# Transformer layer: state-space branch, two-kind attention, gated merge, feed-forward, 512 tokens

A Trainium2 kernel in Tile, and a series of changes to it. Each change is traced through the code, then its result is given.

The kernel walks through weight steps in which TensorE multiplies weights and activations that are each held as a rounded high part and a remainder, three matmuls per product. Between and inside these steps `run_fill` issues queued work: the state-space scan, attention scores, transposes and values, and the merge that rescales the two attention kinds by their row statistics. ScalarE and VectorE empty the PSUM banks, which are handed out in rings, and SBUF homes named `big` and `gat` are reused once their earlier tile has its last reader. The gated branches are then mixed, projected, normalized, passed through the feed-forward part and normalized again. Dependences are tracked through tile accesses in program order, so the step numbers given to `at_step` decide what each read sees.

## The inputs

The reference program's inputs, by name, type and shape:

~~~text
x: float32 [1, 512, 1024]
w_in: float32 [1, 1024, 7168]
b_gate: float32 [1, 2, 1024]
w_attn_br: float32 [1, 512, 1024]
w_ssm_br: float32 [1, 512, 1024]
w_out: float32 [1, 1024, 1024]
ssm_a_re: float32 [1, 32, 64]
ssm_a_im: float32 [1, 32, 64]
ssm_log_dt: float32 [1, 32]
ssm_b_re: float32 [1, 32, 64, 16]
ssm_b_im: float32 [1, 32, 64, 16]
ssm_c_re: float32 [1, 32, 16, 64]
ssm_c_im: float32 [1, 32, 16, 64]
ssm_d: float32 [1, 512]
w_glu: float32 [1, 512, 1024]
ln1_g: float32 [1, 1024]
ln1_b: float32 [1, 1024]
w_ff_gate: float32 [1, 1024, 2816]
w_ff_up: float32 [1, 1024, 2816]
w_ff_down: float32 [1, 2816, 1024]
ln2_g: float32 [1, 1024]
ln2_b: float32 [1, 1024]
~~~

## The kernel

This version passes the check below. Parts that the changes do not touch are left out, as marked.

~~~python
import math
from collections import deque
from contextlib import ExitStack
import numpy as np
import concourse.bass as bass
import concourse.tile as tile
from concourse import mybir
F32 = mybir.dt.float32
F32R = mybir.dt.float32r
I32 = mybir.dt.int32
AF = mybir.ActivationFunctionType
ALU = mybir.AluOpType
P = 128
S = 512
D = 1024
KT = D // P
NTT = S // P
DFF = 2816
NFF = DFF // P
NH = 8
NPAIR = 4
NG = 32
NGP = 16
ALPHA = 2.0 ** 0.25
EPS = 1e-5
RND = 12582912.0
NEG = -1e30
STEPS = [(which, 0, un, c) for which, uns in (("u", range(2)), ("v", range(2)), ("g", range(6)), ("k", range(2)), ("q", range(2)))
# ... lines 29 to 32 left out
N_GLU = len(STEPS)
N_BR = N_GLU + 4
N_OUT = N_BR + 8
N_FF = N_OUT + 8
N_DOWN = N_FF + 2 * NFF
NLAST = 4
TURNS = [[27 + 1.5 * j for j in range(10)], [46, 47.5, 49, 50, 51.5, 52.5, 53.5, 54.5, 55.5, 56.5]]
TOKENS = np.arange(S).reshape(64, 2, 4).transpose(2, 1, 0).reshape(-1)
PLACE = [2 * (j % 4) + j // 4 for j in range(8)]
def by_phase(z):
    return z.rearrange("p (r h c) -> p r h c", r=4, h=2)
def as_phases(z):
    return z.rearrange("p (c h r) -> p r h c", r=4, h=2)
class Later:
    def __init__(self, eng):
        self.eng, self.ops = eng, deque()
    def __getattr__(self, name):
        fn = getattr(self.eng, name)
        return lambda *a, **k: self.ops.append((fn, a, k))
    def take(self, n):
        while n > 0 and self.ops:
            fn, a, k = self.ops.popleft()
            fn(*a, **k)
            n -= 1
    def take_work(self, cols):
        while cols > 0 and self.ops:
            cols -= 100 + math.prod(self.ops[0][1][0].shape[1:])
            self.take(1)
    def take_from(self, other, n):
        for _ in range(n):
            self.ops.append(other.ops.popleft())
    def interleave(self, *others):
        sizes = [len(o.ops) for o in others]
        while any(o.ops for o in others):
            o = max(((len(o.ops) / max(s, 1), -j) for j, (o, s) in enumerate(zip(others, sizes))))
            self.ops.append(others[-o[1]].ops.popleft())
class Weights:
    def __init__(self, nc, pool, split):
        self.nc, self.split_to = nc, split
        self.units, self.raw, self.views = [], {}, {}
        self.free = deque((pool, n) for n in range(3))
        self.held = deque()
        self.pool = pool
        self.n_dma = self.n_split = 0
    def add(self, src, k, slot=None):
        self.units.append((src, k, slot))
    def load(self):
        m = self.n_dma
        if m == len(self.units):
            return
        self.n_dma += 1
        self.raw[m] = self.pool.tile([P, 2048], F32, tag="wraw", name=f"raw{m}", bufs=2)
        self.nc.sync.dma_start(self.raw[m], self.units[m][0])
    def take_slot(self, n):
        pool, j = self.free.popleft()
        self.held.append((pool, j))
        hi = pool.tile([P, 1024], F32R, tag=f"whi{j}", name=f"whi{j}_{n}", bufs=1)
        lo = pool.tile([P, 1024], F32R, tag=f"wlo{j}", name=f"wlo{j}_{n}", bufs=1)
        return hi, lo
    def put(self, n, hi, lo):
        k = self.units[n // 2][1]
        self.views[n] = tuple(z.rearrange("p (k c) -> p k c", k=k) for z in (hi, lo))
    def split(self):
        n = self.n_split
        if n == 2 * len(self.units):
            return
        self.n_split += 1
        m, u = divmod(n, 2)
        slot = self.units[m][2]
        if slot is None:
            hi, lo = self.take_slot(n)
        else:
            z = slot(f"w{n}", F32R)
            hi, lo = z[:, 0:1024], z[:, 1024:2048]
        self.split_to(hi, lo, self.raw[m][:, 1024 * u : 1024 * (u + 1)])
        self.put(n, hi, lo)
        if u == 1:
            del self.raw[m]
            self.load()
    def release(self):
        self.free.append(self.held.popleft())
        self.split()
def emit(ctx, tc, i, out):
    nc = tc.nc
    pe, dve, act, pool, sp = nc.tensor, nc.vector, nc.scalar, nc.gpsimd, nc.sync
    cp = ctx.enter_context(tc.tile_pool(name="cp", bufs=1))
    wp = ctx.enter_context(tc.tile_pool(name="wp", bufs=1))
    ap_ = ctx.enter_context(tc.tile_pool(name="ap_", bufs=4))
    ps = ctx.enter_context(tc.tile_pool(name="ps", bufs=1, space=bass.MemoryType.PSUM))
    dr = ctx.enter_context(tc.tile_pool(name="dr", bufs=1, space=bass.MemoryType.DRAM))
    def bank(n, name):
        return ps.tile([P, 512], F32, tag=f"b{n}", name=name)
    def ring(*ns):
        state = [0]
        def nxt(name):
            state[0] += 1
            return bank(ns[(state[0] - 1) % len(ns)], name)
        return nxt
    dense, scores, turned, outs = ring(0, 1, 2), ring(3, 4), ring(5, 6), ring(7)
    def split(hi, lo, src, scale=None):
        if scale is None:
            act.copy(hi, src)
            dve.tensor_tensor(lo, src, hi.bitcast(F32), op=ALU.subtract)
        else:
            act.mul(hi, src, scale)
            dve.scalar_tensor_tensor(lo, src, scale, hi.bitcast(F32), op0=ALU.mult, op1=ALU.subtract)
    def mm3(dst, a, b, first, last):
        pe.matmul(dst, a[0], b[0], start=first, stop=False)
        pe.matmul(dst, a[0], b[1], start=False, stop=False)
        pe.matmul(dst, a[1], b[0], start=False, stop=last)
    def act_pair(name):
        hi = [ap_.tile([P, 4, 512], F32R, tag="act", name=f"{name}_hi{j}") for j in range(2)]
        lo = [ap_.tile([P, 4, 512], F32R, tag="act", name=f"{name}_lo{j}") for j in range(2)]
        return hi, lo
    def kslice(pair, k, cols=slice(None)):
        return pair[0][k // 4][:, k % 4, cols], pair[1][k // 4][:, k % 4, cols]
    pa_ctx = ExitStack()
    pa = pa_ctx.enter_context(tc.tile_pool(name="pa", bufs=1))
    at = pa_ctx.enter_context(tc.tile_pool(name="at", bufs=2))
    def big(n, name, dt=F32):
        return pa.tile([P, 2048], dt, tag=f"big{n}", name=name)
    def gat(n, name, dt=F32):
        return pa.tile([P, 2048], dt, tag=f"gat{n}", name=name)
    def home(n, name, dt=F32):
        return gat(n[1:], name, dt) if isinstance(n, str) else big(n, name, dt)
    w = Weights(nc, wp, split)
# ... lines 159 to 179 left out
    warm = at.tile([P, 512], F32, tag="tv", name="warm")
    wact = at.tile([P, 1], F32, tag="wact", name="wact", bufs=1)
# ... lines 182 to 185 left out
    small = pa.tile([P, 3, NGP], F32, name="small")
    ident = cp.tile([P, P], F32, name="ident")
# ... lines 188 to 193 left out
    def load_x(k0, k1):
        sp.dma_start(xr[k0 // 4][:, 512 * (k0 % 4) : 512 * (k0 % 4 + k1 - k0)], i["xT"][:, 512 * k0 : 512 * k1])
    def load_u(ks):
        sp.dma_start(wu0[:, :, ks], wu0_src[:, :, ks])
# ... lines 198 to 208 left out
    rope = pa.tile([P, 2, 512], F32, name="rope")
    masks = pa.tile([P, 2, 256], F32, name="masks")
    bgate = pa.tile([P, 16], F32, name="bgate")
# ... lines 212 to 214 left out
    dmat = pa.tile([P, 8, 16], F32, name="dmat")
# ... lines 216 to 225 left out
    def t16():
        return t16s[:, next(n16), :]
    def ts(o, a, s1, op0, s2=None, op1=None, eng=dve):
        if s2 is None:
            eng.tensor_scalar(o, a, s1, None, op0=op0)
        else:
            eng.tensor_scalar(o, a, s1, s2, op0=op0, op1=op1)
    def stt(o, a, s1, b, op0, op1, eng=dve):
        eng.scalar_tensor_tensor(o, a, s1, b, op0=op0, op1=op1)
    def tt(o, a, b, op, eng=dve):
        eng.tensor_tensor(o, a, b, op=op)
    def nearest(o, a, scale, eng):
        ts(o, a, scale, ALU.mult, eng=eng)
        ts(o, o, RND, ALU.add, eng=eng)
        ts(o, o, RND, ALU.subtract, eng=eng)
# ... lines 241 to 305 left out
    def cmul(eng, dst_r, dst_i, ar, ai, br, bi, t0, t1):
        eng.tensor_tensor(dst_r, ar, br, op=ALU.mult)
        eng.tensor_tensor(t0, ai, bi, op=ALU.mult)
        eng.tensor_tensor(dst_i, ar, bi, op=ALU.mult)
        eng.tensor_tensor(t1, ai, br, op=ALU.mult)
        eng.tensor_tensor(dst_r, dst_r, t0, op=ALU.subtract)
        eng.tensor_tensor(dst_i, dst_i, t1, op=ALU.add)
    def bc(a, n):
        return a.unsqueeze(2).broadcast_to([P, NGP, n])
    ptmp = pa.tile([P, 2, NGP, 4], F32, name="ptmp")
    def powers(t, eng):
        for n0 in (1, 2, 4):
            lim = min(t.shape[3], 2 * n0 + 1)
            s, m = slice(n0 + 1, lim), lim - n0 - 1
            cmul(eng, t[:, 0, :, s], t[:, 1, :, s], t[:, 0, :, 1 : m + 1], t[:, 1, :, 1 : m + 1],
                 bc(t[:, 0, :, n0], m), bc(t[:, 1, :, n0], m), ptmp[:, 0, :, :m], ptmp[:, 1, :, :m])
    are, aim, ldt = (small[:, j, :] for j in range(3))
    dtt, er, cr, ci, den, w0, w1, w2, w3, w4 = (t16() for _ in range(10))
    pw = pa.tile([P, 2, NGP, 9], F32, name="pw")
    a8 = pa.tile([P, 2, NGP, 8], F32, name="a8")
    a64 = pa.tile([P, 2, NGP], F32, name="a64")
    neg = pa.tile([P, 2, NGP], F32, name="neg")
    pwn = pa.tile([P, NGP, 8], F32, name="pwn")
# ... lines 329 to 356 left out
    bb = pa.tile([P, 2, NGP, 16], F32, name="bb")
# ... lines 358 to 364 left out
    def step_powers(eng):
        ts(bgate, bgate, 0.5, ALU.mult, eng=eng)
        eng.tensor_copy(a8[:, :, :, 1], pw[:, :, :, 8])
        powers(a8, eng)
        cmul(eng, a64[:, 0], a64[:, 1], a8[:, 0, :, 7], a8[:, 1, :, 7], a8[:, 0, :, 1], a8[:, 1, :, 1],
             ptmp[:, 0, :, 0], ptmp[:, 1, :, 0])
        ts(a8n, a8[:, 1, :, 1], -1.0, ALU.mult, eng=eng)
        ts(a64n, a64[:, 1], -1.0, ALU.mult, eng=eng)
    w.put(0, *w.take_slot(0))
    w.put(1, *w.take_slot(1))
    def split_x(k):
        split(xp[0][k // 4][:, k % 4, :], xp[1][k // 4][:, k % 4, :], xr[k // 4][:, 512 * (k % 4) : 512 * (k % 4) + 512])
    def split_u(ks):
        for e in range(2):
            split(w.views[e][0][:, ks], w.views[e][1][:, ks], wu0[:, e, ks])
# ... lines 380 to 393 left out
    zds = [at.tile([P, 512], F32, tag="tv", name=f"zd{j}") for j in range(2)]
# ... lines 395 to 409 left out
    def by_group(t):
        return t.rearrange("p (g r j h) -> p g r j h", g=8, r=2, j=8)
# ... lines 412 to 416 left out
    def turn_b():
        for r in range(2):
            for par in range(2):
                sp.dma_start(bb2[64 * r : 64 * r + 64, par], bb[64 * par : 64 * par + 64, r])
    def turn_c(gh):
        ca[gh] = gat(1 + gh, f"cas{gh}").rearrange("p (a g e) -> p a g e", a=2, g=8)
        tf = cat[gh].rearrange("p g r j h -> p r g (j h)")
        for r in range(2):
            for par in range(2):
                sp.dma_start(ca[gh][64 * r : 64 * r + 64, par], tf[64 * par : 64 * par + 64, r])
# ... lines 427 to 435 left out
    kdr = dr.tile([NG, 16, 240], F32, name="kdr")
    tm = [None, None]
    zer = pa.tile([16, 1, 112], F32, name="zer")
# ... lines 439 to 460 left out
    def turn_k(j):
        for h in range(2):
            sp.dma_start(tm[h][16 * (7 - j) : 16 * (7 - j) + 16],
                         kdr.rearrange("g h e -> h g e")[:, 16 * h : 16 * h + 16, 16 * (7 - j) : 16 * (7 - j) + 128])
    def proj_tile(ws, name, mid=None):
        b = dense(name)
        for k in range(KT):
            if k == 4 and mid:
                mid()
            mm3(b, (ws[0][:, k, :], ws[1][:, k, :]), kslice(xp, k), k == 0, k == KT - 1)
        return b
    udr = dr.tile([512, 512], F32, name="udr")
    ydr = dr.tile([512, 512], F32, name="ydr")
    ssm = {}
    def u_evac(b, n):
        act.copy(ssm["usb"][:, n, :], b)
    def u_first():
        ssm["usb"] = big(1, "usb").rearrange("p (q t) -> p q t", q=4)
        bs = [dense(f"pu0{e}") for e in range(2)]
        for k in range(KT):
            for e in range(2):
                mm3(bs[e], (w.views[e][0][:, k, :], w.views[e][1][:, k, :]), kslice(xp, k), k == 0, k == KT - 1)
        for e in range(2):
            u_evac(bs[e], e)
    def u_turn():
        act.dma_start(udr.rearrange("(q p) t -> p q t", p=P), ssm["usb"])
        ssm["ut"] = big(2, "ut").rearrange("p (g c) -> p g c", g=NG)
        for j in range(8):
            sp.dma_start(ssm["ut"][16 * (7 - j) : 16 * (7 - j) + 16],
                         udr.rearrange("(g h) (i c) -> i h g c", h=16, i=8)[PLACE[j]])
    def state_inputs(r):
        ut = ssm["ut"]
        if r == 0:
            ssm["sst"] = big(8, "sst").rearrange("p (r s g b) -> p r s g b", r=2, s=8, g=NGP)
        for hf in range(2):
            b = (scores, turned)[r](f"sb{r}{hf}")
            for gp in range(8 * hf, 8 * hf + 8):
                for par in range(2):
                    pe.matmul(b[64 * par : 64 * par + 64, 64 * (gp % 8) : 64 * (gp % 8) + 64],
                              pmT[hf][:, gp % 8, r, 64 * par : 64 * par + 64], ut[:, 2 * gp + par, :],
                              start=True, stop=True)
            act.copy(ssm["sst"][:, r, :, 8 * hf : 8 * hf + 8].rearrange("p s g b -> p g b s"),
                     b.rearrange("p (g b s) -> p g b s", g=8, b=8))
    gx = pa.tile([P, 2, 8, NGP], F32, name="gx")
    e1 = pa.tile([P, 2, NGP], F32, name="e1")
    e2 = pa.tile([P, 2, NGP], F32, name="e2")
# ... lines 507 to 538 left out
    def turn_s():
        late.take(100)
        h2 = big(8, "h2").rearrange("p (a g c) -> p a g c", a=2, g=NGP)
        hf = ssm["hst"].rearrange("p r g b s -> p r g (b s)")
        for r in range(2):
            for par in range(2):
                sp.dma_start(h2[64 * r : 64 * r + 64, par], hf[64 * par : 64 * par + 64, r])
        ssm["h2"] = h2
    def ssm_out(q):
        if q == 0:
            ssm["ysb"] = gat(0, "ysb").rearrange("p (g c) -> p g c", g=NG)
        ysb, ut, h2 = ssm["ysb"], ssm["ut"], ssm["h2"]
        b = turned(f"yb{q}")
        for gl in range(8):
            g = 8 * q + gl
            gp, par = g // 2, g % 2
            d = b[:, 64 * gl : 64 * gl + 64]
            pe.matmul(d, tm[g // 16][:, g % 16, :], ut[:, g, :], start=True, stop=False)
            pe.matmul(d, ca[gp // 8][:, par, gp % 8, :], h2[:, par, gp, :], start=False, stop=True)
        y2 = at.tile([P, 512], F32, tag="sw", name=f"y2_{q}")
        act.square(y2, b)
        ts(y2, y2, 0.044715, ALU.mult, 1.0, ALU.add)
        tt(y2, y2, b, ALU.mult)
        act.activation(y2, y2, AF.Tanh, scale=math.sqrt(2.0 / math.pi))
        stt(ysb[:, 8 * q : 8 * q + 8, :].rearrange("p g c -> p (g c)"), y2, 1.0, b, ALU.add, ALU.mult)
    def turn_y():
        yv = ydr.rearrange("(g h) (i c) -> i h g c", h=16, i=8)
        for j in range(8):
            sp.dma_start(yv[PLACE[j]], ssm["ysb"][16 * j : 16 * j + 16])
        ssm["ych"] = gat(3, "ych")
        sp.dma_start(ssm["ych"].rearrange("p (q t) -> p q t", q=4), ydr.rearrange("(q p) t -> p q t", p=P))
    st = [pa.tile([P, 2, 4, NH], F32, name=f"st{j}") for j in range(2)]
    oa = [None, None]
    def qk_tile(dv, ws, g, hp, name, mid):
        b = proj_tile(ws, f"p{name}{hp}", mid)
        sw = at.tile([P, 512], F32, tag="sw", name=f"sw{name}{hp}")
        cq = at.tile([P, 512], F32, tag="cq", name=f"cq{name}{hp}")
        dve.stream_shuffle(sw, b, list(range(16, 32)) + list(range(16)))
        tt(cq, b, rope[:, 0, :], ALU.mult)
        tt(sw, sw, rope[:, 1, :], ALU.mult)
        if g == 0:
            tt(as_phases(dv[:, hp, :]), by_phase(cq), by_phase(sw), ALU.add)
        else:
            tt(dv[:, hp, :], cq, sw, ALU.add)
    def v_near(dv, ws, hp, mid):
        b = proj_tile(ws, f"pv0{hp}", mid)
        vt = at.tile([P, 512], F32, tag="cq", name=f"vt{hp}")
        act.copy(as_phases(vt), by_phase(b))
        return dv, vt, hp
    def v_turn(dv, vt, hp):
        b = turned(f"tv0{hp}")
        for blk in range(4):
            pe.transpose(b[:, 128 * blk : 128 * blk + 128], vt[:, 128 * blk : 128 * blk + 128], ident)
        act.copy(dv[:, :, 128 * hp : 128 * hp + 128], b.rearrange("p (b c) -> p b c", b=4))
    def v_tile(dv, ws, un, tt2, g, name, mid):
        b = dense(f"p{name}{un}{tt2}")
        for th in range(2):
# ... lines 596 to 598 left out
            for k in range(KT):
                mm3(b[:, 256 * th : 256 * th + 256], kslice(xp, k, slice(128 * tb, 128 * tb + 128)),
                    (ws[k // 4][0][:, k % 4, :], ws[k // 4][1][:, k % 4, :]), k == 0, k == KT - 1)
        act.copy(dv[:, 2 * tt2 : 2 * tt2 + 2, 256 * un : 256 * un + 256], b.rearrange("p (b c) -> p b c", b=2))
    units = {}
    def attn_keys(kind, blk):
        if kind == 0:
            return [(qkv[0], kb) for kb in range(max(blk - 1, 0), blk + 1)]
        return [(qkv[1], blk), (qkv[2], blk)]
    def attn_scores(kind, hp, blks):
        banks = [scores(f"s{kind}{hp}{blks[0]}{hh}") for hh in range(2)]
        both = [(hh, slice(64 * hh, 64 * hh + 64)) for hh in range(2)]
        for j, blk in enumerate(blks):
            qs = slice(128 * blk, 128 * blk + 128)
            ks = attn_keys(kind, blk)
            runs = [(ks[0][0], ks[0][1], len(ks), 0)] if kind == 0 else [(z, kb, 1, c) for c, (z, kb) in enumerate(ks)]
            for z, k0, nk, c in runs:
                for hh, rows in both:
                    pe.matmul(banks[hh][:, 256 * j + 128 * c : 256 * j + 128 * (c + nk)], z[0][rows, hp, qs],
                              z[1][rows, hp, 128 * k0 : 128 * (k0 + nk)], start=True, stop=True)
        for j, blk in enumerate(blks):
            ks = attn_keys(kind, blk)
            n = 128 * len(ks)
            pts = []
            for hh in range(2):
                h = 2 * hp + hh
                pt = at.tile([P, 256], F32, tag="pt", name=f"pt{kind}{h}{blk}", bufs=4)
                mneg, zsum = st[kind][:, 0, blk, h : h + 1], st[kind][:, 1, blk, h : h + 1]
                dve.tensor_tensor_reduce(pt[:, :n], banks[hh][:, 256 * j : 256 * j + n], masks[:, kind, 256 - n : 256],
                                         -0.125, 3e38, ALU.add, ALU.min, mneg)
                act.activation(pt[:, :n], pt[:, :n], AF.Exp, bias=mneg, scale=-1.0, accum_out=zsum)
                pts.append(pt)
            units[kind, hp, blk] = ks, pts
    def attn_turn(kind, hp, blks):
        for blk in blks:
            ks, pts = units[kind, hp, blk]
            n = 128 * len(ks)
            tb = turned(f"t{kind}{hp}{blk}").rearrange("p (h k) -> p h k", h=2)
            for hh in range(2):
                for c in range(len(ks)):
                    cs = slice(128 * c, 128 * c + 128)
                    pe.transpose(tb[:, hh, cs], pts[hh][:, cs], ident)
            tv = at.tile([P, 512], F32, tag="tv", name=f"tv{kind}{hp}{blk}").rearrange("p (h k) -> p h k", h=2)
            act.copy(tv[:, :, 0:n], tb[:, :, 0:n])
            units[kind, hp, blk] = ks, tv
    def attn_values(kind, hp, blks):
        if blks[0] == 0:
            units["o", kind] = outs(f"o{kind}{hp}")
        ob = units["o", kind]
        for blk in blks:
            ks, tv = units.pop((kind, hp, blk))
            for c, (z, kb) in enumerate(ks):
                for hh in range(2):
                    h = 2 * hp + hh
                    pe.matmul(ob[64 * hh : 64 * hh + 64, 128 * blk : 128 * blk + 128],
                              z[2][:, kb, 64 * h : 64 * h + 64], tv[:, hh, 128 * c : 128 * c + 128],
                              start=(c == 0), stop=(c == len(ks) - 1))
        if blks[-1] == 3:
            if hp == 0:
                oa[kind] = big((8, 0)[kind], f"oa{kind}").rearrange("p (q t) -> p q t", q=4)
            act.copy(oa[kind][:, hp, :], ob)
    merged = {}
    def merge_stats():
        sel = at.tile([8, NPAIR, P], F32, tag="sw", name="sel")
        sp.dma_start(sel, i["sel"])
        stt_ = big(1, "sts")
        sts = [[stt_[0:8, 512 * (2 * k + e) : 512 * (2 * k + e + 1)] for e in range(2)] for k in range(2)]
        for kind in range(2):
            for e in range(2):
                b = turned(f"stb{kind}{e}")
                for blk in range(4):
                    pe.transpose(b[0:8, 128 * blk : 128 * blk + 128], st[kind][:, e, blk, :], ident)
                if kind == 0:
                    dve.tensor_copy(by_phase(sts[kind][e]), as_phases(b[0:8]))
                else:
                    dve.tensor_copy(sts[kind][e], b[0:8])
        mg = at.tile([8, 512], F32, tag="sw", name="mg")
        tt(mg, sts[0][0], sts[1][0], ALU.min)
        for kind in range(2):
            tt(sts[kind][0], mg, sts[kind][0], ALU.subtract)
        for kind in range(2):
            act.activation(sts[kind][0], sts[kind][0], AF.Exp)
        merged.update(sel=sel, sts=sts)
    def merge_weights():
        sts = merged["sts"]
        zg = at.tile([8, 512], F32, tag="cq", name="zg")
        for kind in range(2):
            tt(sts[kind][1], sts[kind][0], sts[kind][1], ALU.mult)
        tt(zg, sts[0][1], sts[1][1], ALU.add)
        dve.reciprocal(zg, zg)
        merged["z"] = zg
    def merge_split():
        sts = merged["sts"]
        selr = at.tile([8, NPAIR, P], F32R, tag="tv", name="selr")
        dve.tensor_copy(selr, merged["sel"])
        hl = big(3, "whl", F32R)
        whl = [[hl[0:8, 512 * (2 * k + e) : 512 * (2 * k + e + 1)] for e in range(2)] for k in range(2)]
        for kind in range(2):
            tt(sts[kind][0], sts[kind][0], merged["z"], ALU.mult)
        for kind in range(2):
            act.copy(whl[kind][0], sts[kind][0])
        for kind in range(2):
            tt(whl[kind][1], sts[kind][0], whl[kind][0].bitcast(F32), ALU.subtract)
        merged.update(sel=selr, w=whl)
        for j, n in (("g1", "h"), (1, "l")):
            merged[n] = home(j, f"at{n}", F32R).rearrange("p (q t) -> p q t", q=4)
    def merge_pair(hp):
        wb = [turned(f"wb{hp}{k}") for k in range(2)]
        for kind in range(2):
            for e in range(2):
                pe.matmul(wb[kind], merged["sel"][:, hp, :], merged["w"][kind][e], start=(e == 0), stop=(e == 1))
        tt(oa[1][:, hp, :], oa[1][:, hp, :], wb[1], ALU.mult)
        a1 = at.tile([P, 512], F32, tag="cq", name=f"a1{hp}")
        tt(by_phase(a1), as_phases(oa[0][:, hp, :]), by_phase(wb[0]), ALU.mult)
        tt(a1, a1, oa[1][:, hp, :], ALU.add)
        split(merged["h"][:, hp, :], merged["l"][:, hp, :], a1)
    gts = [None] * 4
    def gate_tile(ws, un, c, mid):
        ch = 2 * un + c
        if ch % 4 == 0:
            gts[ch // 4] = big((4, 5, 7, 6)[ch // 4], f"gt{ch // 4}").rearrange("p (q t) -> p q t", q=4)
        b = proj_tile(ws, f"pg{ch}", mid)
        act.activation(gts[ch // 4][:, ch % 4, :], b, AF.Tanh, bias=bgate[:, ch : ch + 1], scale=0.5)
    gluin = {}
    def split_y():
        yh = gat(2, "yh", F32R)
        gluin["y"] = [z.rearrange("p (q t) -> p q t", q=4) for z in (yh, ssm["ych"].bitcast(F32R))]
        src = ssm["ych"].rearrange("p (q t) -> p q t", q=4)
        for q in range(4):
            split(*(z[:, q, :] for z in gluin["y"]), src[:, q, :], 0.5)
    qkv = [None] * 3
    fill = {}
    def at_step(n, fn, *a):
        fill.setdefault(n, []).append((fn, a))
    def run_fill(n):
        for fn, a in fill.pop(n, ()):
            fn(*a)
    def state_products():
        for gh in range(2):
            outer(late, zss[gh], bb, pw[:, :, :, 1:9], None, gh)
        outer(la, cat[0], c_raw, pw, pwn, 0)
        step_powers(lb)
        late.interleave(la, lb)
        outer(late, cat[1], c_raw, pw, pwn, 1)
    def drip(first, last, cols):
        for k in range(int(2 * first), int(2 * last)):
            at_step(0.5 * k, late.take_work, cols)
    def drain():
        late.take(1000)
    at_step(2, late.take, 24)
    at_step(2.5, late.take, 24)
    at_step(3, late.take, 24)
    at_step(3.5, drain)
    at_step(3.5, state_products)
    drip(4, 11, 2000)
    at_step(3.5, u_turn)
    at_step(4, turn_b)
    at_step(6.5, make_pm, 0)
    at_step(8, make_pm, 1)
    at_step(8.5, state_inputs, 0)
    at_step(9, state_inputs, 1)
    at_step(11, drain)
    for gh in range(2):
        at_step(11, turn_c, gh)
    at_step(11, scan)
    at_step(14, make_k)
    drip(11.5, 20, 1600)
    for j in range(8):
        at_step(15.5 + 0.5 * j, turn_k, j)
    at_step(20, turn_s)
    for q in range(4):
        at_step(22.5 + 0.5 * q, ssm_out, q)
    at_step(24.5, turn_y)
    pairs = [(hp, blks) for hp in range(NPAIR) for blks in ((0, 1), (2, 3))]
    for kind in range(2):
        for j, n in enumerate(TURNS[kind]):
            if j >= 2:
                at_step(n, attn_values, kind, *pairs[j - 2])
            if j < len(pairs):
                at_step(n, attn_scores, kind, *pairs[j])
            if 0 < j <= len(pairs):
                at_step(n, attn_turn, kind, *pairs[j - 1])
    at_step(55, split_y)
    at_step(56, merge_stats)
    at_step(57, merge_weights)
    at_step(58, merge_split)
    for hp in range(NPAIR):
        at_step(59.5 + hp, merge_pair, hp)
    late.take(2)
    w.split()
    u_first()
    late.take(20)
    w.release()
    w.release()
    for n in range(2, N_GLU):
        kind, g, un, c = STEPS[n]
        def mid(n=n):
            run_fill(n)
        if kind == "u":
            u_evac(proj_tile(w.views[n], f"pu{un}{c}", mid), 2 * un + c)
        elif kind == "g":
            gate_tile(w.views[n], un, c, mid)
        else:
            if un == 0 and c == 0:
                dv = home({"k": (1, "g2", "g0"), "q": (6, 2, 1), "v": (3, "g1", 3)}[kind][g], f"{kind}{g}")
                if qkv[g] is None:
                    qkv[g] = [None] * 3
                qkv[g]["qkv".index(kind)] = dv.rearrange("p (b c) -> p b c", b=4)
            dv = qkv[g]["qkv".index(kind)]
            if kind == "v" and g == 0:
                at_step(n + 1, v_turn, *v_near(dv, w.views[n], 2 * un + c, mid))
            elif kind == "v":
                v_tile(dv, (w.views[n - c], w.views[n - c + 1]), un, c, g, f"v{g}", mid)
            else:
                qk_tile(dv, w.views[n], g, 2 * un + c, f"{kind}{g}", mid)
        if kind != "v" or g == 0:
            w.release()
        elif c == 1:
            w.release()
            w.release()
        run_fill(n + 0.5)
    gh_, gl_ = (home(j, f"g{n}", F32R).rearrange("p (q t) -> p q t", q=4) for j, n in (("g0", "h"), (2, "l")))
    glu = ring(0, 1, 2, 3)
    for n in range(4):
        ws = w.views[N_GLU + n]
        bs = []
        for e in range(2):
            b = glu(f"gl{n}{e}")
            co = slice(128 * e, 128 * e + 128)
            for k in range(4):
                mm3(b, (ws[0][:, k, co], ws[1][:, k, co]), (gluin["y"][0][:, k, :], gluin["y"][1][:, k, :]), k == 0, k == 3)
            bs.append(b)
        run_fill(N_GLU + n)
        th = at.tile([P, 512], F32, tag="sw", name=f"th{n}")
        act.activation(th, bs[1], AF.Tanh, scale=0.5)
        stt(th, th, 1.0, bs[0], ALU.add, ALU.mult)
        split(gh_[:, n, :], gl_[:, n, :], th, 0.5)
        w.release()
        run_fill(N_GLU + n + 0.5)
    mx = act_pair("mix")
    for n in range(8):
        ws = w.views[N_BR + n]
        src = (gh_, gl_) if n < 4 else (merged["h"], merged["l"])
        bs = []
        for c in range(2):
            b = glu(f"b{n}{c}")
            co = slice(128 * c, 128 * c + 128)
            if c == 1:
                run_fill(N_BR + n)
            for k in range(4):
                mm3(b, (ws[0][:, k, co], ws[1][:, k, co]), (src[0][:, k, :], src[1][:, k, :]), k == 0, k == 3)
            bs.append(b)
        for c in range(2):
            ch = 2 * (n % 4) + c
            t0, t1 = gts[ch // 4][:, ch % 4, :], gts[2 + ch // 4][:, ch % 4, :]
            if n < 4:
                stt(t1, t1, 1.0, bs[c], ALU.add, ALU.mult)
            else:
                stt(t0, t0, 1.0, bs[c], ALU.add, ALU.mult)
                tt(t0, t0, t1, ALU.add)
                hi, lo = kslice(mx, ch)
                split(hi, lo, t0, 0.5)
        w.release()
        run_fill(N_BR + n + 0.5)
    pa_ctx.close()
    pb = ctx.enter_context(tc.tile_pool(name="pb", bufs=1))
    bt = ctx.enter_context(tc.tile_pool(name="bt", bufs=2))
    w.free.extend((pb, n) for n in range(3, 5))
    def ffslot(name, dt=F32):
        return pb.tile([P, 2048], dt, tag="ff", name=name, bufs=11)
    xn = [ffslot(f"xn{j}").rearrange("p (t d) -> p t d", t=2) for j in range(2)]
    lnb = ffslot("lnb").rearrange("p (e d) -> p e d", e=2)
    hn = pb.tile([P, NTT, D], F32, name="hn")
    epsb = pb.tile([P, 1], F32, name="epsb")
    pool.memset(epsb, -0.5)
    def rstd(mv):
        ts(mv[:, 2:3], mv[:, 1:2], EPS, ALU.add)
        pool.tensor_tensor(mv[:, 3:4], mv[:, 2:3], epsb, op=ALU.pow)
    def norm_first(z, mv, ln, cs):
        stt(z[:, cs], z[:, cs], mv[:, 0:1], ln[:, 0, cs], ALU.subtract, ALU.mult)
    def norm_second(z, mv, ln, cs):
        stt(z[:, cs], z[:, cs], mv[:, 3:4], ln[:, 1, cs], ALU.mult, ALU.add)
    halves = [slice(512 * e, 512 * e + 512) for e in range(2)]
    def normalize(z, mv, ln):
        for cs in halves:
            norm_first(z, mv, ln, cs)
        for cs in halves:
            norm_second(z, mv, ln, cs)
    def normalize_shared(z, mv, ln):
        nm = bt.tile([P, 1], F32, tag="nm", name="nm")
        lo, hi = halves
        norm_first(z, mv, ln, lo)
        stt(nm, mv[:, 0:1], -1.0, mv[:, 3:4], ALU.mult, ALU.mult)
        norm_second(z, mv, ln, lo)
        act.activation(z[:, hi], z[:, hi], AF.Identity, bias=nm, scale=mv[:, 3:4])
        pool.tensor_tensor(z[:, hi], z[:, hi], ln[:, 0, hi], op=ALU.mult)
        pool.tensor_tensor(z[:, hi], z[:, hi], ln[:, 1, hi], op=ALU.add)
    bst1 = [bt.tile([P, 2, 6], F32, name=f"bsta{t}", bufs=1) for t in range(NTT)]
    hp_ = tuple([ffslot(f"h{n}{j}", F32R).rearrange("p (k t) -> p k t", k=4) for j in range(2)] for n in "hl")
    def wo_mm(d, n, t):
        ws = w.views[N_OUT + n]
        for k in range(2):
            kk = 2 * (n % 4) + k
            mm3(d, kslice(mx, kk, slice(128 * t, 128 * t + 128)), (ws[0][:, k, :], ws[1][:, k, :]), kk == 0, kk == KT - 1)
    def wo_out(d, t, e):
        cs = slice(512 * e, 512 * e + 512)
        stt(hn[:, t, cs], xn[t // 2][:, t % 2, cs], ALPHA, d, ALU.mult, ALU.add)
        dve.bn_stats(bst1[t][:, e, :], hn[:, t, cs])
    hturn = ring(4, 5, 6, 7)
    def turn_h(t):
        z = hn[:, t, :]
        tsl = slice(128 * t, 128 * t + 128)
        for j in range(2):
            b = hturn(f"hb{t}{j}")
            for e in range(4):
                k = 4 * j + e
                pe.transpose(b[:, 128 * e : 128 * e + 128], z[:, 128 * k : 128 * k + 128], ident)
            split(hp_[0][j][:, :, tsl], hp_[1][j][:, :, tsl], b.rearrange("p (e c) -> p e c", e=4))
    od = [bank(4 + t, f"wo0{t}") for t in range(NTT)]
    for n in range(4):
        for t in range(NTT):
            wo_mm(od[t], n, t)
        if n < 3:
# ... lines 922 to 924 left out
            if n == 1:
                for j in range(2):
                    sp.dma_start(xn[j], i["x"].rearrange("(t p) d -> p t d", p=P)[:, 2 * j : 2 * j + 2, :])
                sp.dma_start(lnb, i["ln1"].unsqueeze(0).broadcast_to([P, 2, D]))
    for t in range(NTT):
        wo_out(od[t], t, 0)
    od = [bank(t, f"wo1{t}") for t in range(NTT)]
    w.release()
    mvs = [bt.tile([P, 4], F32, name=f"mva{t}", bufs=1) for t in range(NTT)]
    for t in range(NTT):
# ... lines 935 to 940 left out
        wo_out(od[t], t, 1)
        dve.bn_aggr(mvs[t][:, 0:2], bst1[t])
        rstd(mvs[t])
        if t < 2:
# ... lines 945 to 950 left out
    def ff_mm(f, e, cs):
        if (f, e) not in fb:
            fb[f, e] = bank((2 * f + e) % 8, f"fg{f}{e}")
        ws = w.views[N_FF + 2 * f + e]
        for k in range(KT):
            mm3(fb[f, e][:, cs], (ws[0][:, k, :], ws[1][:, k, :]), kslice(hp_, k, cs), k == 0, k == KT - 1)
    def ff_gate(f):
        if f % 2 == 0:
            if f < 14:
                slot = ffslot(f"ff{f // 2}", F32R)
                ffs.append(slot.rearrange("p (e c t) -> p e c t", e=2, c=2))
            else:
                slot = ap_.tile([P, 4, 512], F32R, tag="act", name=f"ff{f // 2}")
                ffs.append(slot.rearrange("p (e c) t -> p e c t", e=2))
        cur = ffs[-1]
        th = bt.tile([P, 512], F32, tag="fth", name=f"fth{f}")
        act.activation(th, fb[f, 0], AF.Tanh, scale=0.5)
        stt(th, th, 1.0, fb[f, 0], ALU.add, ALU.mult)
        tt(th, th, fb[f, 1], ALU.mult)
# ... lines 970 to 984 left out
    lnb2 = ffslot("lnb2").rearrange("p (e d) -> p e d", e=2)
    act.dma_start(lnb2, i["ln2"].unsqueeze(0).broadcast_to([P, 2, D]))
    out_rows = out.rearrange("(c h r) d -> r h c d", r=NTT, h=2)
    def store(queues, t, z, cs):
        for h, q in enumerate(queues):
            q.dma_start(out_rows[t, h][:, cs], z[64 * h : 64 * h + 64, cs])
    acc = [[bank((4 + 2 * t + e) % 8, f"dn{t}{e}") for e in range(2)] for t in range(NTT)]
    def down(dst, k, t, cs, first, last):
        f, c = k // 2, k % 2
        ws = w.views[N_DOWN + k]
        mm3(dst, (ffs[f][:, 0, c, 128 * t : 128 * t + 128], ffs[f][:, 1, c, 128 * t : 128 * t + 128]),
            (ws[0][:, 0, cs], ws[1][:, 0, cs]), first, last)
# ... lines 997 to 1004 left out
    for t in range(NTT):
        z = hn[:, t, :]
        bst = bt.tile([P, 4, 6], F32, tag="bst", name=f"bstb{t}")
        mv = bt.tile([P, 4], F32, tag="mv", name=f"mvb{t}")
        if t < NTT - 1:
            for e, cs in enumerate(halves):
                for k in range(NFF - NLAST, NFF):
                    down(acc[t][e], k, t, cs, False, k == NFF - 1)
                stt(z[:, cs], z[:, cs], ALPHA, acc[t][e], ALU.mult, ALU.add)
                dve.bn_stats(bst[:, e, :], z[:, cs])
            dve.bn_aggr(mv[:, 0:2], bst[:, 0:2])
            rstd(mv)
            normalize_shared(z, mv, lnb2)
            for cs in halves:
                store((sp, sp), t, z, cs)
            continue
        quarters = [slice(256 * q, 256 * q + 256) for q in range(4)]
        for q, cs in enumerate(quarters):
# ... lines 1023 to 1025 left out
            tt(z[:, cs], z[:, cs], b, ALU.add)
            dve.bn_stats(bst[:, q, :], z[:, cs])
        dve.bn_aggr(mv[:, 0:2], bst)
        rstd(mv)
        for cs in halves:
            norm_first(z, mv, lnb2, cs)
        for q, cs in zip(((sp, act), (act, sp), (sp, act)), (halves[0], *quarters[2:])):
            norm_second(z, mv, lnb2, cs)
            store(q, t, z, cs)
def constants():
    f32 = np.float32
    half = 32
    inv = (f32(10000.0) ** (-np.arange(half, dtype=f32) / f32(half))).astype(f32)
    ang = (TOKENS.astype(f32)[:, None] * inv[None, :]).astype(f32).astype(np.float64)
    p = np.arange(P)
    fr = ((p % 64) // 32) * 16 + p % 16
    sgn = np.where((p % 32) >= 16, 1.0, -1.0)
    cos = np.cos(ang).astype(f32).T[fr]
    sin = (np.sin(ang).astype(f32).T[fr] * sgn[:, None]).astype(f32)
    rope = np.stack([cos, sin], 1)
    order = np.arange(P)
    q, j = order[:, None], order[None, :]
    near = np.concatenate([j >= q, j <= q], 1)
    order = TOKENS[:P] // 4
    q, j = order[:, None], order[None, :]
    far = np.concatenate([j <= q, (j <= q) & ((q - j) % 4 == 0)], 1)
    masks = np.stack([near, far], 1)
    masks = np.where(masks, f32(0.0), f32(NEG)).astype(f32)
    sel = np.zeros((8, NPAIR, P), f32)
    for hp in range(NPAIR):
        for m in range(P):
            sel[2 * hp + m // 64, hp, m] = 1.0
    return {"rope": rope, "masks": masks, "sel": sel, "ident": np.eye(P, dtype=f32)}
def layout(a):
    x = a["x"][0][TOKENS]
    w = a["w_in"][0]
    hd = np.concatenate([np.arange(0, 16), np.arange(32, 48), np.arange(16, 32), np.arange(48, 64)])
    perm = (np.arange(NH)[:, None] * 64 + hd[None, :]).reshape(-1)
    parts = [w[:, 4608:5120]]
    for g in range(3):
        parts.append(w[:, 1536 + 512 * g : 1536 + 512 * g + 512][:, perm])
        parts.append(w[:, 512 * g : 512 * g + 512][:, perm])
        parts.append(w[:, 3072 + 512 * g : 3072 + 512 * g + 512])
    parts.append(w[:, 5120:])
    def units(m, nk, cols):
        k, c = m.shape
        t = m.reshape(k // (nk * P), nk, P, c // cols, cols).transpose(0, 3, 2, 1, 4)
        return np.ascontiguousarray(t.reshape(-1, P, nk * cols))
    def pairs(m, nk, cols):
        k, c = m.shape
        t = m.reshape(nk, P, c // (2 * cols), 2, cols).transpose(2, 1, 3, 0, 4)
        return t.reshape(-1, P, 2 * nk * cols)
    glu = np.stack([a["w_glu"][0][:, :512].reshape(512, 4, P), a["w_glu"][0][:, 512:].reshape(512, 4, P)], 2)
    gu = np.stack([a["w_ff_gate"][0].reshape(D, NFF, P), a["w_ff_up"][0].reshape(D, NFF, P)], 2).reshape(D, 2 * DFF)
    parts = [units(p, 8, 256) if j in (6, 9) else pairs(p, 8, P) for j, p in enumerate(parts)]
    def state(m):
        return m.reshape(NGP, 2, 64, *m.shape[2:]).transpose(1, 2, 0, *range(3, m.ndim + 1)).reshape(P, NGP, *m.shape[2:])
    are, aim = state(a["ssm_a_re"][0]), state(a["ssm_a_im"][0])
    ldt = state(np.broadcast_to(a["ssm_log_dt"][0][:, None], (NG, 64)))
    br, bi = (state(a[n][0]).reshape(P, 256) for n in ("ssm_b_re", "ssm_b_im"))
    cr, ci = (state(a[n][0].transpose(0, 2, 1)).reshape(P, 256) for n in ("ssm_c_re", "ssm_c_im"))
    dm = np.zeros((4, 32, 8, 16), np.float32)
    d = a["ssm_d"][0].reshape(8, 4, 16)
    for h in range(16):
        dm[:, h, :, h] = d[:, :, h].T
    xT = x.T.reshape(KT, P, S).transpose(1, 0, 2).reshape(P, KT * S)
    return {
        "x": x, "xT": xT, "w_in": np.concatenate(parts), "w_br": np.concatenate([units(a[n][0], 4, 256).reshape(2, 2, P, 1024).transpose(0, 2, 1, 3).reshape(2, P, 2048)
                                for n in ("w_ssm_br", "w_attn_br")]),
        "w_glu": pairs(glu.reshape(512, 1024), 4, 256), "w_out": units(a["w_out"][0], 4, 512)[[0, 2, 1, 3]],
        "w_gu": pairs(gu, 8, P), "w_dn": units(a["w_ff_down"][0], 2, 1024),
        "bgate": a["b_gate"][0].reshape(16, P).T, "ssm_small": np.stack([are, aim, ldt], 1),
        "ssm_bc": np.stack([np.stack([br, bi], 1), np.stack([cr, ci], 1)], 1),
        "dmat": dm.reshape(P, 8, 16), "ln1": np.stack([a["ln1_g"][0], a["ln1_b"][0]]),
        "ln2": np.stack([a["ln2_g"][0], a["ln2_b"][0]]),
    }
def build(inputs):
# ... lines 1103 to 1106 left out
    aps = {k[3:]: nc.dram_tensor(k, v.shape, mybir.dt.from_np(v.dtype), kind="ExternalInput").ap()
           for k, v in arrays.items()}
    out = nc.dram_tensor("out_dram", (S, D), F32, kind="ExternalOutput").ap()
# ... lines 1110 to 1114 left out
def kernel(**inputs):
    from concourse.bass_utils import run_bass_kernel_spmd
    nc, arrays = build(inputs)
    r = run_bass_kernel_spmd(nc, [arrays], core_ids=[0])
    return np.asarray(r.results[0]["out_dram"]).reshape(1, S, D)
~~~

## The check

Each version is built for the chip and then run in the instruction-level simulator with its race detector on. The run must end, and the outputs must be finite and agree with the reference within bounds. A version can fail by a data race (a PSUM bank conflict among them), a semaphore race, a deadlock, NaN or inf, wrong values, a read of memory that it has not written, or a refusal by the build. The simulator fills memory that was never written with NaN and refuses most reads of bytes that still belong to an earlier tile. Tile gives a tile its slot at its first write; tiles of one tag take their slots in the order in which the code first writes them, while other ready work may be reordered; a deadlock over slots is found when the kernel is built.

## Change 1, to the kernel above

~~~diff
--- before.py
+++ after.py
@@ -658,55 +658,55 @@
                 oa[kind] = big((8, 0)[kind], f"oa{kind}").rearrange("p (q t) -> p q t", q=4)
             act.copy(oa[kind][:, hp, :], ob)
     merged = {}
-    def merge_stats():
-        sel = at.tile([8, NPAIR, P], F32, tag="sw", name="sel")
-        sp.dma_start(sel, i["sel"])
-        stt_ = big(1, "sts")
-        sts = [[stt_[0:8, 512 * (2 * k + e) : 512 * (2 * k + e + 1)] for e in range(2)] for k in range(2)]
-        for kind in range(2):
-            for e in range(2):
-                b = turned(f"stb{kind}{e}")
-                for blk in range(4):
-                    pe.transpose(b[0:8, 128 * blk : 128 * blk + 128], st[kind][:, e, blk, :], ident)
-                if kind == 0:
-                    dve.tensor_copy(by_phase(sts[kind][e]), as_phases(b[0:8]))
-                else:
-                    dve.tensor_copy(sts[kind][e], b[0:8])
-        mg = at.tile([8, 512], F32, tag="sw", name="mg")
-        tt(mg, sts[0][0], sts[1][0], ALU.min)
-        for kind in range(2):
-            tt(sts[kind][0], mg, sts[kind][0], ALU.subtract)
-        for kind in range(2):
-            act.activation(sts[kind][0], sts[kind][0], AF.Exp)
-        merged.update(sel=sel, sts=sts)
-    def merge_weights():
-        sts = merged["sts"]
-        zg = at.tile([8, 512], F32, tag="cq", name="zg")
-        for kind in range(2):
-            tt(sts[kind][1], sts[kind][0], sts[kind][1], ALU.mult)
-        tt(zg, sts[0][1], sts[1][1], ALU.add)
-        dve.reciprocal(zg, zg)
-        merged["z"] = zg
+    def merge_stats(kind):
+        if kind == 0:
+            merged["s"] = [[rope[0:8, e, :] for e in range(2)]]
+            sp.dma_start(rope[64:104, 0], i["sel"].rearrange("h p m -> h (p m)"))
+        else:
+            z = big(1, "sts")
+            merged["s"].append([z[0:8, 512 * e : 512 * (e + 1)] for e in range(2)])
+            merged["raw"] = z
+        for e in range(2):
+            b = turned(f"stb{kind}{e}")
+            for blk in range(4):
+                pe.transpose(b[0:8, 128 * blk : 128 * blk + 128], st[kind][:, e, blk, :], ident)
+            if kind == 0:
+                dve.tensor_copy(by_phase(merged["s"][0][e]), as_phases(b[0:8]))
+            else:
+                dve.tensor_copy(merged["s"][1][e], b[0:8])
+    def merge_shift():
+        (m0, _), (m1, _) = merged["s"]
+        mg = merged["raw"][0:8, 1024:1536]
+        tt(mg, m0, m1, ALU.min)
+        for m in (m0, m1):
+            tt(m, mg, m, ALU.subtract)
+        for m in (m0, m1):
+            act.activation(m, m, AF.Exp)
+    def merge_sum():
+        (m0, z0), (m1, z1) = merged["s"]
+        merged["z"] = zg = merged["raw"][0:8, 1536:2048]
+        tt(z0, m0, z0, ALU.mult)
+        tt(z1, m1, z1, ALU.mult)
+        tt(zg, z0, z1, ALU.add)
+    def merge_reciprocal():
+        dve.reciprocal(merged["z"], merged["z"])
     def merge_split():
-        sts = merged["sts"]
-        selr = at.tile([8, NPAIR, P], F32R, tag="tv", name="selr")
-        dve.tensor_copy(selr, merged["sel"])
+        sel = at.tile([40, NPAIR, P], F32R, tag="tv", name="selr")
         hl = big(3, "whl", F32R)
-        whl = [[hl[0:8, 512 * (2 * k + e) : 512 * (2 * k + e + 1)] for e in range(2)] for k in range(2)]
-        for kind in range(2):
-            tt(sts[kind][0], sts[kind][0], merged["z"], ALU.mult)
-        for kind in range(2):
-            act.copy(whl[kind][0], sts[kind][0])
-        for kind in range(2):
-            tt(whl[kind][1], sts[kind][0], whl[kind][0].bitcast(F32), ALU.subtract)
-        merged.update(sel=selr, w=whl)
-        for j, n in (("g1", "h"), (1, "l")):
-            merged[n] = home(j, f"at{n}", F32R).rearrange("p (q t) -> p q t", q=4)
+        merged.update(sel=sel, w=[hl[0:40, 512 * k : 512 * (k + 1)] for k in range(2)])
+        act.copy(sel, rope[64:104, 0].rearrange("h (p m) -> h p m", p=NPAIR))
+        pool.memset(hl[0:40, 0:1024].bitcast(F32), 0.0)
+        for (m, _), w_ in zip(merged["s"], merged["w"]):
+            tt(m, m, merged["z"], ALU.mult)
+            act.copy(w_[0:8], m)
+            tt(w_[32:40], m, w_[0:8].bitcast(F32), ALU.subtract)
     def merge_pair(hp):
+        if hp == 0:
+            for j, n in (("g1", "h"), (1, "l")):
+                merged[n] = home(j, f"at{n}", F32R).rearrange("p (q t) -> p q t", q=4)
         wb = [turned(f"wb{hp}{k}") for k in range(2)]
         for kind in range(2):
-            for e in range(2):
-                pe.matmul(wb[kind], merged["sel"][:, hp, :], merged["w"][kind][e], start=(e == 0), stop=(e == 1))
+            pe.matmul(wb[kind], merged["sel"][:, hp, :], merged["w"][kind], start=True, stop=True)
         tt(oa[1][:, hp, :], oa[1][:, hp, :], wb[1], ALU.mult)
         a1 = at.tile([P, 512], F32, tag="cq", name=f"a1{hp}")
         tt(by_phase(a1), as_phases(oa[0][:, hp, :]), by_phase(wb[0]), ALU.mult)
@@ -779,11 +779,14 @@
             if 0 < j <= len(pairs):
                 at_step(n, attn_turn, kind, *pairs[j - 1])
     at_step(55, split_y)
-    at_step(56, merge_stats)
-    at_step(57, merge_weights)
-    at_step(58, merge_split)
+    at_step(52, merge_stats, 0)
+    at_step(55.5, merge_stats, 1)
+    at_step(56.5, merge_shift)
+    at_step(57.5, merge_sum)
+    at_step(58, merge_reciprocal)
+    at_step(59, merge_split)
     for hp in range(NPAIR):
-        at_step(59.5 + hp, merge_pair, hp)
+        at_step(60 + hp, merge_pair, hp)
     late.take(2)
     w.split()
     u_first()
@@ -834,6 +837,7 @@
         stt(th, th, 1.0, bs[0], ALU.add, ALU.mult)
         split(gh_[:, n, :], gl_[:, n, :], th, 0.5)
         w.release()
+        run_fill(N_GLU + n)
         run_fill(N_GLU + n + 0.5)
     mx = act_pair("mix")
     for n in range(8):
@@ -1051,10 +1055,11 @@
     far = np.concatenate([j <= q, (j <= q) & ((q - j) % 4 == 0)], 1)
     masks = np.stack([near, far], 1)
     masks = np.where(masks, f32(0.0), f32(NEG)).astype(f32)
-    sel = np.zeros((8, NPAIR, P), f32)
+    sel = np.zeros((40, NPAIR, P), f32)
     for hp in range(NPAIR):
         for m in range(P):
-            sel[2 * hp + m // 64, hp, m] = 1.0
+            for part in (0, 32):
+                sel[part + 2 * hp + m // 64, hp, m] = 1.0
     return {"rope": rope, "masks": masks, "sel": sel, "ident": np.eye(P, dtype=f32)}
 def layout(a):
     x = a["x"][0][TOKENS]
~~~

The merge of the two attention kinds is divided into smaller steps, places statistics and selector in `rope` and `big1`, and replaces two accumulating matmuls per kind by one over 40 rows. Two things are to be checked: whether every `qk_tile` read of `rope` precedes its overwriting by `merge_stats(0)`, and whether rows 0:8, 8:32 and 32:40 of `merged["w"]` match the rows of `sel`.

View `n` is half `n % 2` of weight unit `n // 2`, and `pairs(p, 8, P)` packs column tiles `2 * un` and `2 * un + 1` into one unit. Query and key tiles 2 and 3 thus take steps 2m and 2m+1. `attn_scores(1, 2, (0, 1))`, at 51.5, reads tile 2 of `qkv[1]` and `qkv[2]`, so 2m is at most 50 and tile 3 comes at step 51 or earlier. Kind 0 scores its last pair at 37.5, so the tiles of `qkv[0]` are earlier still. `merge_stats(0)` is issued inside step 52, after every `qk_tile` read of `rope`; the tracked dependence holds back its copies and its DMA. `sts` takes `big1` at 55.5, after the last reader of the query tile of `qkv[2]` there, `attn_scores(1, 3, (2, 3))` at 54.5. The merge steps from 56.5 to 60 follow the order of their data.

That DMA brings 40 rows of 512 values into `rope[64:104, 0]`, clear of the statistics in rows 0:8. `sel` has ones at rows `2 * hp + m // 64` and 32 above, and zeros in 8:32. `merged["w"]` is cleared over 0:40, then takes the high part in 0:8 and the remainder in 32:40. The Trainium skill's TensorE page gives a matmul as `lhsT.T @ rhs`, so each output row is high plus low of one head.

Verdict: it passes the check.

Result: the version passed the check.

## Change 2, on top of change 1

~~~diff
--- before.py
+++ after.py
@@ -699,7 +699,7 @@
         for (m, _), w_ in zip(merged["s"], merged["w"]):
             tt(m, m, merged["z"], ALU.mult)
             act.copy(w_[0:8], m)
-            tt(w_[32:40], m, w_[0:8].bitcast(F32), ALU.subtract)
+            tt(w_[0:8], m, w_[0:8].bitcast(F32), ALU.subtract)
     def merge_pair(hp):
         if hp == 0:
             for j, n in (("g1", "h"), (1, "l")):
@@ -831,7 +831,6 @@
             for k in range(4):
                 mm3(b, (ws[0][:, k, co], ws[1][:, k, co]), (gluin["y"][0][:, k, :], gluin["y"][1][:, k, :]), k == 0, k == 3)
             bs.append(b)
-        run_fill(N_GLU + n)
         th = at.tile([P, 512], F32, tag="sw", name=f"th{n}")
         act.activation(th, bs[1], AF.Tanh, scale=0.5)
         stt(th, th, 1.0, bs[0], ALU.add, ALU.mult)
~~~

The low part of each merge weight is written to `w_[0:8]` instead of `w_[32:40]`, and the GLU loop's earlier `run_fill(N_GLU + n)` call is removed. Two things are to be checked: whether `merge_reciprocal` and `merge_split` still run before `merge_pair` needs their results, and whether the 40 rows of `merged["w"]` sum under `sel` to the full weight.

The input projection has 4 `u` tiles, 36 query, key and value tiles and 16 gate tiles, so `N_GLU` is 56. With the earlier call gone, the call after `w.release()` issues step 58, `merge_reciprocal`, at n = 2 and step 59, `merge_split`, at n = 3. `merge_sum` at 57.5 belongs to n = 1, and `merge_pair` starts at 60 in the next loop. The order sum, reciprocal, split, pair is kept.

In `merge_split`, `pool.memset` writes zeros to `hl[0:40, 0:1024]`. For each kind `act.copy(w_[0:8], m)` stores the rounded weight. The next line, `tt(w_[0:8], m, w_[0:8].bitcast(F32), ALU.subtract)`, reads that rounded weight and writes the difference over it. Rows 0:8 end with the remainder alone, and rows 32:40 still hold zeros.

`sel` has its ones at rows 0:8 and 32:40, so each row of `wb` is the remainder plus zero. Both products in `merge_pair` are scaled by what the rounding cut off, and the attention branch nearly vanishes from the output.

Verdict: it gives wrong values.

Result: the version gave wrong values.

~~~text
output 0 (1, 512, 1024): relative error 5.332e-02 (under 2e-2 is asked for); farthest at (0, 0, 357): -3.3193600177764893 for 4.995641708374023
~~~

## Change 3, on top of change 1

~~~diff
--- before.py
+++ after.py
@@ -831,7 +831,6 @@
             for k in range(4):
                 mm3(b, (ws[0][:, k, co], ws[1][:, k, co]), (gluin["y"][0][:, k, :], gluin["y"][1][:, k, :]), k == 0, k == 3)
             bs.append(b)
-        run_fill(N_GLU + n)
         th = at.tile([P, 512], F32, tag="sw", name=f"th{n}")
         act.activation(th, bs[1], AF.Tanh, scale=0.5)
         stt(th, th, 1.0, bs[0], ALU.add, ALU.mult)
~~~

The GLU loop's earlier `run_fill(N_GLU + n)` call is removed, so those fills run from the call after `w.release()`. Two things are to be checked: whether `merge_shift`, `merge_sum`, `merge_reciprocal`, `merge_split` and `merge_pair` are still issued in the order of their data, and whether the `sw` and `tv` slots and the PSUM banks can all be released in the new order of first writes.

`N_GLU` is 56: 4 `u` tiles, 36 query, key and value tiles and 16 gate tiles. `merge_shift` at 56.5 and `merge_sum` at 57.5 use the half-step call, which stays. `merge_reciprocal` at 58 and `merge_split` at 59 now go out after `w.release()` for n = 2 and n = 3, still behind 57.5. `merge_pair` runs at 60 to 63 in the branch loop, and `merged["h"]` is first read there at n = 4, step 64. Every read follows its write.

Steps 58 and 59 are the only fills that move, and neither takes a PSUM bank. The GLU banks are read by the `th` activation and the `stt` after it, with no need of a fill. In this loop tag `sw` carries only `th`, whose last reader is the `split` of the same trip. `selr` needs one of two `tv` slots; the last two `tv` tiles come at 55.5 and are read by `attn_values` at 56.5. That call is also the last reader of the value tile in `big3`, so `whl` gets its home.

Verdict: it passes the check.

Result: the version passed the check.
